# Two-layer modulated transformer: cached attention, then retention, each with an MLP

A Trainium2 kernel in raw Bass for eight cores, and a series of changes to it. Each change is traced through the code, then its result is given.

The kernel keeps the activations of three 512-token tiles in `xT` and the normalised bf16 copy in `hT`, and runs layer 0 (attention over cached and new keys) and then layer 1 (retention), each followed by an MLP. Weight blocks enter a stream in the order in which `wblk` is called, and `prefetch` loads them into four slots of `wsl`, which `release` returns. `mod_blk` turns a weight block into four columns of `modT`; with `spread=True` its 32 matmuls and its `fin` wait in `tiny_q` and are popped between other matmuls or by `drain`. `S.op` and `S.dma` keep the last writer and the readers of each `Buf` and wait on semaphore counts before an instruction is issued. The QKV phase is a pipeline of 30 items with stages `s0` to `s4`, and the `NX` table adds further work after some of its steps.

## The inputs

The reference program's inputs, by name, type and shape, before any split over the cores:

~~~text
x_prompt: float32 [16, 256, 1024]
x_sample: float32 [8, 1024, 1024]
cache_k: float32 [8, 1, 512, 2, 128]
cache_v: float32 [8, 1, 512, 2, 128]
state_ret: float32 [8, 1, 2, 4, 256, 256]
c: float32 [8, 1024]
c_ctx: float32 [1024]
w_mod: float32 [2, 1024, 6144]
b_mod: float32 [2, 6144]
norm_g: float32 [2, 2, 1024]
attn_w_qkv: float32 [1, 1024, 1536]
attn_q_norm: float32 [1, 128]
attn_k_norm: float32 [1, 128]
attn_w_o: float32 [1, 1024, 1024]
ret_w_qkvg: float32 [1, 1024, 4096]
ret_decay_logit: float32 [1, 2, 4]
ret_gn_w: float32 [1, 1024]
ret_w_o: float32 [1, 1024, 1024]
mlp_w1: float32 [2, 1024, 4096]
mlp_w2: float32 [2, 4096, 1024]
final_norm_g: float32 [1024]
~~~

## The kernel

This version passes the check below. Parts that the changes do not touch are left out, as marked.

~~~python
import numpy as np
import concourse.bass as bass
import concourse.mybir as mybir
from concourse.bass_utils import run_bass_kernel_spmd
F32 = mybir.dt.float32
BF16 = mybir.dt.bfloat16
I32 = mybir.dt.int32
AF = mybir.ActivationFunctionType
ALU = mybir.AluOpType
NCORES = 8
D = 1024
NT = 1536
EPS = 1e-6
NSLOT = 4
SAME_ENGINE_SYNC = True
class Buf:
    __slots__ = ("name", "w", "r", "sem", "nd", "excl")
    def __init__(self, name, sem=None):
        self.name = name
        self.excl = False
        self.w = None
        self.r = []
        self.sem = sem
        self.nd = 0
class Eng:
    def __init__(self, name, eng, sem, is_pe=False):
        self.name = name
        self.eng = eng
# ... lines 29 to 33 left out
class Sched:
# ... lines 35 to 40 left out
    def add_engine(self, name, eng, is_pe=False):
        sem = self.nc.alloc_semaphore(name=f"sem_{name}")
# ... lines 43 to 46 left out
    def dma_buf(self, name):
        sem = self.nc.alloc_semaphore(name=f"dsem_{name}")
        self.sems["d:" + name] = sem
        return Buf(name, sem="d:" + name)
    def _wait(self, e, deps):
# ... lines 52 to 57 left out
        for k, v in best.items():
            if e.seen.get(k, 0) < v:
                e.eng.wait_ge(self.sems[k], v)
                e.seen[k] = v
    @staticmethod
    def _deps(reads, writes):
        deps = []
        for b in reads:
# ... lines 66 to 73 left out
        return deps
    def op(self, ename, fn, reads=(), writes=(), inc=True):
        e = self.engs[ename]
        self._wait(e, self._deps(reads, writes))
        ins = fn()
        tok = (e.name, e.count + 1)
# ... lines 80 to 91 left out
        return ins
    def dma(self, qname, out, in_, reads=(), writes=(), chan=None, arena=True):
        e = self.engs[qname]
        self._wait(e, self._deps(reads, writes))
        cb = chan if chan is not None else (list(writes) + list(reads))[0]
        assert cb.sem is not None, cb.name
        ins = e.eng.dma_start(out=out, in_=in_)
        ins.then_inc(self.sems[cb.sem], 16)
        cb.nd += 1
        tok = (cb.sem, 16 * cb.nd)
        for b in writes:
            b.w = tok
            b.r = []
        for b in reads:
            b.r.append(tok)
        (self.dma_toks if arena else self.other_toks).append(tok)
        return ins
# ... lines 109 to 132 left out
    def next(self):
        x = self.items[self.i % len(self.items)]
        self.i += 1
        return x
class Blk:
    def __init__(self, parts):
        self.parts = parts
        self.slot = None
        self.buf = None
        self.idx = None
def run_pipeline(items, offsets):
# ... lines 144 to 153 left out
    return out
def pipeline_steps(items, offsets):
    out = []
    n = len(items)
    if n == 0:
        return out
    for s_ in range(n + max(offsets)):
        cur = []
        for k, off in enumerate(offsets):
            i = s_ - off
            if 0 <= i < n and items[i][k] is not None:
                cur.append(items[i][k])
        out.append(cur)
    return out
def build(nsteps=None, dbg=False):
    nc = bass.Bass("TRN2", target_bir_lowering=False)
    S = Sched(nc)
# ... lines 171 to 175 left out
    def din(name, shape):
        return nc.dram_tensor(name, shape, F32, kind="ExternalInput").ap()
    def dout(name, shape):
        return nc.dram_tensor(name, shape, F32, kind="ExternalOutput").ap()
# ... lines 180 to 193 left out
    xT = nc.alloc_sbuf_tensor("xT", [128, 3, 8, 512], F32)
    hT = nc.alloc_sbuf_tensor("hT", [128, 8, NT], BF16)
    wsl = nc.alloc_sbuf_tensor("wsl", [128, NSLOT, 4096], BF16)
    sqr = nc.alloc_sbuf_tensor("sqr", [128, 4, 512], BF16)
    rsr = nc.alloc_sbuf_tensor("rsr", [128, 4, 512], F32)
    tmr = nc.alloc_sbuf_tensor("tmr", [128, 3, 512], F32)
    identf = nc.alloc_sbuf_tensor("identf", [128, 128], F32)
    identb = nc.alloc_sbuf_tensor("identb", [128, 128], BF16)
    onesb = nc.alloc_sbuf_tensor("onesb", [128, 128], BF16)
    PTb = nc.alloc_sbuf_tensor("PTb", [128, 128], BF16)
    modT = nc.alloc_sbuf_tensor("modT", [128, 2, 48, 2], F32)
    cst = nc.alloc_sbuf_tensor("cst_sb", [128, 170], F32)
# ... lines 206 to 212 left out
    gsT = nc.alloc_sbuf_tensor("gsT", [128, 2, 2, 8, 2], F32)
    scT = nc.alloc_sbuf_tensor("scT", [128, 8, 2], BF16)
    Lt = nc.alloc_sbuf_tensor("Lt", [128, 8], F32)
    nLt = nc.alloc_sbuf_tensor("nLt", [128, 8], F32)
    dk = nc.alloc_sbuf_tensor("dk", [128, 2, 2, 4], F32)
    bB = nc.alloc_sbuf_tensor("bB", [128, 4], F32)
    mhalf = nc.alloc_sbuf_tensor("mhalf", [128, 2], F32)
    ln16 = nc.alloc_sbuf_tensor("ln16", [128, 1], F32)
    cdt = nc.alloc_sbuf_tensor("cdt", [128, 8], F32)
    maskt = nc.alloc_sbuf_tensor("maskt", [128, 4, 384], F32)
    smallt = nc.alloc_sbuf_tensor("smallt", [128, 4, 24], F32)
    ARENA_BYTES = 74 * 1024
    arena = nc.alloc_sbuf_tensor("arena", [128, ARENA_BYTES // 2], BF16)
    ps = nc.alloc_psum_tensor("ps", [128, 8, 512], F32)
# ... lines 227 to 241 left out
    AR = Arena()
# ... lines 243 to 260 left out
    slot_bufs = [S.dma_buf(f"slot{i}") for i in range(NSLOT)]
    def mm(out, lhsT, rhs, start, stop, r, w, inc=True):
        return S.op("pe", lambda: nc.tensor.matmul(out, lhsT, rhs, start=start, stop=stop), r, w, inc)
    def tr(out, in_, ident, r, w, inc=True):
        return S.op("pe", lambda: nc.tensor.transpose(out, in_, ident), r, w, inc)
    def act(out, in_, func, r, w, bias=None, scale=None):
        kw = {}
        if bias is not None:
            kw["bias"] = bias
        if scale is not None:
            kw["scale"] = scale
        return S.op("act", lambda: nc.scalar.activation(out=out, in_=in_, func=func, **kw), r, w)
    def tt(out, in0, in1, op, r, w, eng="dve"):
        e = nc.vector if eng == "dve" else nc.gpsimd
        return S.op(eng, lambda: e.tensor_tensor(out=out, in0=in0, in1=in1, op=op), r, w)
    def ts(out, in0, s1, s2, op0, op1, r, w, eng="dve"):
        e = nc.vector if eng == "dve" else nc.gpsimd
        if op1 is None:
            return S.op(eng, lambda: e.tensor_scalar(out=out, in0=in0, scalar1=s1, scalar2=None, op0=op0), r, w)
        return S.op(eng, lambda: e.tensor_scalar(out=out, in0=in0, scalar1=s1, scalar2=s2, op0=op0, op1=op1), r, w)
    def stt(out, in0, scalar, in1, op0, op1, r, w):
        return S.op("dve", lambda: nc.vector.scalar_tensor_tensor(out=out, in0=in0, scalar=scalar, in1=in1, op0=op0, op1=op1), r, w)
    def cp(eng, out, in_, r, w):
        if eng == "act":
            return act(out, in_, AF.Copy, r, w)
        e = nc.vector if eng == "dve" else nc.gpsimd
        return S.op(eng, lambda: e.tensor_copy(out, in_), r, w)
# ... lines 288 to 292 left out
    stream_pos = [0]
    def mkblk(parts):
        b = Blk(parts)
        b.idx = len(stream)
# ... lines 297 to 301 left out
    def prefetch():
        while stream_pos[0] < min(len(stream), hold[0]) and len(free_slots) > reserve[0]:
# ... lines 304 to 309 left out
            stream_pos[0] += 1
    def ensure(blk):
        prefetch()
        assert blk.slot is not None, blk.idx
    def release(blk):
        free_slots.append(blk.slot)
        prefetch()
    def v8(flat):
        return flat.rearrange("p (k n) -> p k n", k=8)
    def wblk(src):
        return mkblk([(lambda f: f[:, 0:src.shape[1]], src)])
    b_id = Buf("ident")
# ... lines 322 to 364 left out
        def f():
            S.dma("sp", xT[:, t], d_xT[:, t], writes=[b_xT[kc][t] for kc in range(8)], chan=b_xd[t],
                  arena=False)
        return f
    tiny_q = []
    def drain():
        while tiny_q:
            tiny_q.pop(0)()
    def mod_blk(l, hb, bank=None, spread=False):
        blk = wblk(d_wmod[l, hb])
        def emit():
            ensure(blk)
            sv = v8(wsl[:, blk.slot, :])
            bk = 7 if spread else (bank_ring.next() if bank is None else bank)
            ops = []
            for oc in range(4):
                for kc in range(8):
                    ops.append(lambda oc=oc, kc=kc: mm(ps[:, bk, oc * 2:oc * 2 + 2], sv[:, kc, oc * 128:(oc + 1) * 128], scT[:, kc, :],
                                                       kc == 0, kc == 7, [blk.buf, b_const], [b_ps[bk]], inc=(kc == 7)))
            def fin():
                w = hb // 2
                c0 = hb * 4
                pv = ps[:, bk, 0:8].rearrange("p (c n) -> p c n", n=2)
                for n in range(2):
                    tt(modT[:, l, c0:c0 + 4, n], pv[:, :, n], bmodt[:, l, c0:c0 + 4], ALU.add, [b_ps[bk], b_const], [b_mod[l][w]])
                release(blk)
                if hb in (3, 9):
                    wn = 0 if hb == 3 else 1
                    wsc = 1 if hb == 3 else 4
                    for n in range(2):
                        stt(gsT[:, l, wn, :, n], modT[:, l, wsc * 8:wsc * 8 + 8, n], 1.0, ngt[:, l, wn, :], ALU.add, ALU.mult,
                            [b_mod[l][wsc], b_const], [b_gs[l][wn]])
            if spread:
                tiny_q.extend(ops)
                tiny_q.append(fin)
            else:
                for o_ in ops:
                    o_()
                fin()
        return emit
    def sq_any():
        u = sq_ring.next()
        return sqr[:, u, :], b_sq[u]
    def tm_any():
        u = tm_ring.next()
        return tmr[:, u, :], b_tm[u]
    def tile_norm(l, wn, t, sqv=None, c0=0, w=512):
        n = 1 if t < 2 else 0
        wsh = 0 if wn == 0 else 3
        sl = slice(t * 512 + c0, t * 512 + c0 + w)
        cs = slice(c0, c0 + w)
        ru = t + 1
        sqs = {}
        def sq(kc):
            def f():
                sqs[kc] = (hT[:, kc, sl], b_hT[kc][t]) if sqv is None else sqv()
                act(sqs[kc][0], xT[:, t, kc, cs], AF.Square, [b_xT[kc][t]], [sqs[kc][1]])
            return f
        def ones():
            bk = bank_ring.next()
            for kc in range(8):
                mm(ps[:, bk, 0:w], onesb[:], sqs[kc][0], kc == 0, kc == 7, [sqs[kc][1], b_id], [b_ps[bk]], inc=(kc == 7))
            act(rsr[:, ru, cs], ps[:, bk, 0:w], AF.Ln, [b_ps[bk], b_id], [b_rs[ru]], bias=epsb[:, 0:1], scale=1.0 / D)
            act(rsr[:, ru, cs], rsr[:, ru, cs], AF.Exp, [b_rs[ru]], [b_rs[ru]], scale=-0.5)
        def xm(kcs):
            def f():
                for kc in kcs:
                    u = tm_ring.next()
                    tt(tmr[:, u, :], xT[:, t, kc, cs], rsr[:, ru, cs], ALU.mult, [b_xT[kc][t], b_rs[ru]], [b_tm[u]])
                    g_ = gsT[:, l, wn, kc, n:n + 1]; sh = modT[:, l, wsh * 8 + kc, n:n + 1]
                    if kc != 3:
                        act(hT[:, kc, sl], tmr[:, u, :], AF.Identity, [b_tm[u], b_gs[l][wn], b_mod[l][wsh]], [b_hT[kc][t]], bias=sh, scale=g_)
                    else:
                        ts(hT[:, kc, sl], tmr[:, u, :], g_, sh, ALU.mult, ALU.add, [b_tm[u], b_gs[l][wn], b_mod[l][wsh]], [b_hT[kc][t]])
            return f
        def xf(kcs):
            def f():
                for kc in kcs:
                    x_ = xT[:, t, kc, cs]; xb = b_xT[kc][t]
                    stt(x_, x_, fngt[:, kc:kc + 1], rsr[:, ru, cs], ALU.mult, ALU.mult, [xb, b_rs[ru], b_const], [xb])
                k0 = kcs[0]
                S.dma("sp", o_yT[:, t, k0:k0 + 2, cs], xT[:, t, k0:k0 + 2, cs], reads=[b_xT[k][t] for k in kcs], chan=b_xd[t])
            return f
        body = xm if l is not None else xf
        return sq, [ones] + [body((2 * i, 2 * i + 1)) for i in range(4)]
    def tile_proj(lhs, rhs, resid, norms, parts=((0, 0, 512), (1, 0, 512), (2, 0, 512))):
        out = []
        prev = []
        for (t, c0, w), nm in zip(parts, norms):
            for oc in range(8):
                def grp(oc=oc, t=t, c0=c0, w=w, nm=nm):
                    bk = bank_ring.next()
                    for c in range(8):
                        la, lb = lhs(c, oc); ra, rb = rhs(c, t)
# ... lines 459 to 465 left out
        return out, prev
    def mix(groups, extra, start):
        out = []
        ex = list(extra)
# ... lines 470 to 474 left out
    def proj_ws(blk, nchunk, kcn, slot_view, rhs_fn, rhs_bufs_fn, evac_fn, tiles=(0, 1, 2), after_tile=None):
        ensure(blk)
        sv = slot_view(wsl[:, blk.slot, :])
        def grp(oc, t):
            bk = bank_ring.next()
            for kc in range(kcn):
# ... lines 481 to 500 left out
    def tsl(t):
        return slice(t * 512, (t + 1) * 512)
    A = {}
    def attn_alloc():
# ... lines 505 to 517 left out
        A["b_kT"] = [[Buf(f"kT{h}_{r}") for r in range(4)] for h in range(2)]
        A["b_V"] = [Buf(f"V{r}") for r in range(4)]
        A["b_V1"] = Buf("Vone")
        A["b_P"] = [Buf(f"P{u}") for u in range(8)]
        A["b_tab"] = S.dma_buf("atab"); A["b_tabc"] = S.dma_buf("atabc")
        A["b_qn"] = [Buf(f"qn{i}") for i in range(4)]
        A["b_scr"] = [S.dma_buf(f"scr{i}") for i in range(4)]
        A["b_ntm"] = [Buf(f"ntm{i}") for i in range(2)]
        A["b_ckb"] = S.dma_buf("ckb")
        A["b_cvb"] = S.dma_buf("cvb"); A["b_cvc"] = S.dma_buf("cvc"); A["b_V0"] = Buf("V0")
        A["P_ring"] = Ring(list(range(4, 12)) + list(range(4))); A["qn_ring"] = Ring(range(4)); A["t1_ring"] = Ring([(tmr[:, 0, :], b_tm[0]), (tmr[:, 1, :], b_tm[1]), (A["t1c"], Buf("t1c"))])
        A["main_ring"] = Ring([0, 1, 2, 3]); A["aux_ring"] = Ring([4, 5, 6])
        A["ntm_ring"] = Ring([(A["scr"][:, i * 512:(i + 1) * 512], A["b_ntm"][i]) for i in range(2)]
                             + [(maskt[:].rearrange("p a n -> p (a n)")[:, i * 512:(i + 1) * 512], b_early[i]) for i in range(3)])
        A["t2_ring"] = Ring([(tmr[:, 2, :], [b_tm[2]]), (A["P"][:, 4 * 512:6 * 512].bitcast(F32), [A["b_P"][4], A["b_P"][5]])])
        rq2 = A["P"][:, 6 * 512:8 * 512].bitcast(F32)
        A["rq_ring"] = Ring([(rsr[:, 0, :], [b_rs[0]]), (rq2, [A["b_P"][6], A["b_P"][7]]), (A["rq3"], [Buf("rq3")])])
    def attn_vone():
        S.op("pool", lambda: nc.gpsimd.memset(A["V"][:, :, :, 128:130], 1.0), [], [A["b_V1"]])
    def attn_tab():
        S.dma("sp", A["cos"], d_cosA[:, :], writes=[A["b_tabc"]])
        S.dma("sp", A["sin"], d_sinA[:, :], writes=[A["b_tab"]])
    def attn_cache():
        S.dma("pool", A["kT"][:, :, 0:512], d_ckT[:, :, :], writes=[A["b_kT"][0][0], A["b_kT"][1][0]], chan=A["b_ckb"])
        for hh in range(2):
            S.dma("pool", A["V"][:, 0:4, hh, 0:128], d_cv[:, hh * 128:(hh + 1) * 128].rearrange("(c p) n -> p c n", p=128),
                  writes=[A["b_V"][0] if hh else A["b_V0"]], chan=A["b_cvb"] if hh else A["b_cvc"])
    def qk_items(blk, heads, is_k):
        items = []
        gcol = 1 if is_k else 0
        for (oc, hd) in heads:
            for t in range(3):
                st = {}
                sl = tsl(t)
                def s0(oc=oc, t=t, st=st, sl=sl):
                    ensure(blk)
                    sv = v8(wsl[:, blk.slot, :])
                    bk = A["main_ring"].next()
                    st["bk"] = bk
                    for kc in range(8):
                        mm(ps[:, bk, :], sv[:, kc, oc * 128:(oc + 1) * 128], hT[:, kc, sl], kc == 0, kc == 7,
                           [blk.buf, b_hT[kc][t]], [b_ps[bk]], inc=(kc == 7))
                        if tiny_q and kc < 7:
                            tiny_q.pop(0)()
                    u = sq_ring.next()
                    st["sq"] = u
                    act(sqr[:, u, :], ps[:, bk, :], AF.Square, [b_ps[bk]], [b_sq[u]])
                def s1(st=st):
                    u = st["sq"]
                    b2 = A["aux_ring"].next()
                    mm(ps[:, b2, :], onesb[:], sqr[:, u, :], True, True, [b_sq[u], b_id], [b_ps[b2]])
                    rq, rqb = A["rq_ring"].next()
                    st["rq"] = (rq, rqb)
                    act(rq, ps[:, b2, :], AF.Ln, [b_ps[b2], b_id], rqb, bias=epsb[:, 0:1], scale=1.0 / 128)
                    act(rq, rq, AF.Exp, rqb, rqb, scale=-0.5)
                def s2(hd=hd, t=t, st=st, sl=sl):
                    bk = st["bk"]
                    rq, rqb = st["rq"]
# ... lines 576 to 583 left out
                    else:
# ... lines 585 to 589 left out
                        S.dma("sp", o_nkT[hd], kn32, reads=ub, chan=A["b_scr"][hd])
                def s3(t=t, st=st, sl=sl):
                    if t >= 2:
                        return
# ... lines 594 to 599 left out
                    tt(t1, A["qn"][:, qi, :], A["cos"][:, sl], ALU.mult, [A["b_qn"][qi], A["b_tabc"]], [t1b], eng="pool")
                def s4(hd=hd, t=t, st=st, sl=sl):
                    if t >= 2:
                        return
                    b3 = st["b3"]; t1, t1b = st["t1"]
                    t2, t2b = A["t2_ring"].next()
                    tt(t2, ps[:, b3, :], A["sin"][:, sl], ALU.mult, [b_ps[b3], A["b_tab"]], t2b)
                    if is_k:
                        dst = A["kT"][:, hd, 512 + t * 512:512 + (t + 1) * 512]; db = A["b_kT"][hd][1 + t]
                    else:
                        dst = A["qT"][:, hd, sl]; db = A["b_qT"][hd][t]
                    tt(dst, t1, t2, ALU.add, [t1b] + t2b, [db], eng=("pool" if hd % 2 else "dve"))
                items.append([s0, s1, s2, s3, s4, t])
        return items
    def v_group(blk, tc):
        def f():
            ensure(blk)
            sv = v8(wsl[:, blk.slot, :])
            nvst = maskt[:].rearrange("p a n -> p (a n)")[:, 0:1024].rearrange("p (j c) -> p j c", j=4)
            t = tc // 4
            bk = A["aux_ring"].next()
            for kc in range(8):
                mm(ps[:, bk, 0:256], hT[:, kc, tc * 128:(tc + 1) * 128], sv[:, kc, 256:512], kc == 0, kc == 7,
                   [blk.buf, b_hT[kc][t]], [b_ps[bk]], inc=(kc == 7))
                if tiny_q and kc < 7:
                    tiny_q.pop(0)()
            if tc < 8:
                cp("dve", A["V"][:, 4 + tc, :, 0:128], ps[:, bk, 0:256].rearrange("p (h n) -> p h n", h=2), [b_ps[bk]], [A["b_V"][1 + t]])
                return
            cp("dve", nvst[:, tc - 8, :], ps[:, bk, 0:256], [b_ps[bk]], [b_early[0], b_early[1]])
            cp("act", A["V"][:, 4 + tc, :, 0:128], nvst[:, tc - 8, :].rearrange("p (h n) -> p h n", h=2), [b_early[0], b_early[1]], [A["b_V"][3]])
            if tc == 11:
                S.dma("sp", o_nv.rearrange("(j p) c -> p j c", p=128), nvst, reads=[b_early[0], b_early[1]], chan=A["b_scr"][2])
        return f
    def attention_steps():
        long_ = [dict(h=h, t=t, q0=t * 512, qn=512, kcs=list(range(12))) for t in range(2) for h in range(8)]
        short = [dict(h=h, t=2, q0=1024 + pbi * 256, qn=512, kcs=[12 + 2 * pbi, 13 + 2 * pbi], pair=True) for pbi in range(2) for h in range(0, 8, 2)]
        items = []
        for i, it in enumerate(long_):
            items.append(it)
            if i >= 1 and i % 2 and short:
                items.append(short.pop(0))
            if i == 12 and short:
                items.append(short.pop(0))
        assert not short
        s_ring = Ring([0, 2])
# ... lines 646 to 651 left out
        def kbuf(kvh, kc):
# ... lines 653 to 656 left out
            return A["b_kT"][kvh][3]
        def vbuf(kc):
            if kc < 4:
                return A["b_V"][0]
            if kc < 12:
                return A["b_V"][1 + (kc - 4) // 4]
            return A["b_V"][3]
# ... lines 664 to 670 left out
        def att_begin():
            toks = lambda bs: [tk for b in bs for tk in b.r + ([b.w] if b.w else [])]
            A["b_P24"] = list(A["b_P"])
            for i in range(16):
                b = Buf(f"P24_{i}")
                b.r = toks([A["b_tabc"], A["b_tab"]] if i < 8 else A["b_scr"] + A["b_ntm"])
                A["b_P24"].append(b)
        def S_step(it, j, kcs):
            def f():
                h = it["h"]; kvh = h // 4
                bk = s_ring.next()
                qv, qb = qview(it)
                for i, kc in enumerate(kcs):
                    mm(pv2(ps[:, bk + i, :], it), A["kT"][:, kvh, kc * 128:(kc + 1) * 128], qv, True, True, [kbuf(kvh, kc)] + qb, [b_ps[bk + i]])
                    if tiny_q:
                        tiny_q.pop(0)()
                u = A["P_ring"].next()
                it["st"][j] = u
                act(A["P24"][:, u * 1024:(u + 1) * 1024].rearrange("p (b n) -> p b n", b=2), ps[:, bk:bk + 2, :], AF.Exp, [b_ps[bk], b_ps[bk + 1]],
                    [A["b_P24"][2 * u], A["b_P24"][2 * u + 1]], scale=128.0 ** -0.5)
            return f
        def PV_part(it, lo, hi):
            def f():
                kvh = it["h"] // 4
                nk_ = len(it["kcs"])
                for x in range(lo, hi):
                    qc, i = divmod(x, nk_)
                    if qc % 2 == 0 and i == 0:
                        it["acc", qc // 2] = acc_ring.next()
                    ob = it["acc", qc // 2]
                    o0 = (qc % 2) * 129
                    u = it["st"][i - i % 2]
                    kc = it["kcs"][i]
                    p0 = u * 1024 + (i % 2) * 512 + qc * 128
                    mm(ps[:, ob, o0:o0 + 129], A["P24"][:, p0:p0 + 128], A["V"][:, kc, kvh, 0:129], i == 0, i == nk_ - 1,
                       [vbuf(kc), A["b_V0"], A["b_V1"], A["b_P24"][2 * u + i % 2]], [b_ps[ob]], inc=(i == nk_ - 1 or x == hi - 1))
                    if tiny_q and x % 4 == 3:
                        tiny_q.pop(0)()
                    if i == nk_ - 1 and qc % 2 == 1:
                        a = qc // 2
                        if a == 0:
                            it["on"] = A["on_ring"].next()
                        oi = it["on"]
                        ov = ps[:, ob, 0:258].rearrange("p (c n) -> p c n", n=129)
                        su = small_ring.next()
                        rc = smallt[:, su, 0:2]
                        S.op("dve", lambda ov=ov, rc=rc: nc.vector.reciprocal(rc, ov[:, :, 128]), [b_ps[ob]], [b_small[su]])
                        tt(A["qn"][:, oi, a * 256:(a + 1) * 256].rearrange("p (c n) -> p c n", c=2), ov[:, :, 0:128],
                           rc.unsqueeze(2).broadcast_to([128, 2, 128]), ALU.mult, [b_ps[ob], b_small[su]], [A["b_on"][oi][a]])
                        late.append((pos[0], F_part(it, a)))
            return f
        def F_part(it, a):
            def f():
                h = it["h"]; q0 = it["q0"]; oi = it["on"]
                ob = it["acc", a]
                pb = ps[:, ob, 384:512].bitcast(BF16)
                for c in range(2):
                    qc = 2 * a + c
                    tr(pb[:, c * 128:(c + 1) * 128], A["qn"][:, oi, qc * 128:(qc + 1) * 128], identb[:], [A["b_on"][oi][a], b_id], [b_ps[ob]], inc=(c == 1))
                if it.get("pair"):
                    dst = hT[:, h + a, q0:q0 + 256]; db = b_hT[h + a][2]
                else:
                    dst = hT[:, h, q0 + a * 256:q0 + (a + 1) * 256]; db = b_hT[h][it["t"]]
                cp("dve", dst, pb, [b_ps[ob]], [db])
# ... lines 735 to 738 left out
            def f():
                while late and (n == 0 or late[0][0] + 2 <= n):
                    late.pop(0)[1]()
# ... lines 742 to 753 left out
        LAG = 6
        out = [att_begin, on_begin]
        n = len(micro)
        for i in range(n + LAG):
            if i < n:
                out.append(S_step(*micro[i]))
            if i >= LAG:
                out.append(F_due(i))
                out.append(lambda i=i: pos.__setitem__(0, i))
                out.append(parts[i - LAG])
        return out, F_due(0)
    def resid_evac(l, wg, oc_base):
        def f(oc, t, bk, c0=0, w=512):
            n = 1 if t < 2 else 0
            o = oc_base + oc
            x_ = xT[:, t, o, c0:c0 + w]
            stt(x_, ps[:, bk, 0:w], modT[:, l, wg * 8 + o, n:n + 1], x_, ALU.mult, ALU.add,
                [b_ps[bk], b_mod[l][wg], b_xT[o][t]], [b_xT[o][t]])
        return f
    M = {}
    def mlp_alloc():
        AR.reset()
        bank_ring.items = list(range(7))
        M["h1"] = AR.bf(8 * 4 * 512).rearrange("p (u k n) -> p u k n", u=8, k=4)
        M["rt"] = AR.f32(4 * 512).rearrange("p (r n) -> p r n", r=4)
        M["b_h1"] = [Buf(f"h1_{u}") for u in range(8)]
        M["b_rt"] = [Buf(f"rt{u}") for u in range(4)]
        M["h1_ring"] = Ring(range(8)); M["rt_ring"] = Ring(range(4))
    def mlp_steps(l, extras, head_tail, norms, parts=None):
        steps = []
        units = {}
        def w1_step(g):
            blk = wblk(d_w1[l, g])
            def f():
                us = [M["h1_ring"].next() for _ in range(3)]
                units[g] = us
                def ev(oc, t, bk):
                    r = M["rt_ring"].next()
                    act(M["rt"][:, r, :], ps[:, bk, :], AF.Relu, [b_ps[bk]], [M["b_rt"][r]])
                    tt(M["h1"][:, us[t], oc, :], M["rt"][:, r, :], M["rt"][:, r, :], ALU.mult, [M["b_rt"][r]], [M["b_h1"][us[t]]])
                if g > 0:
                    proj_ws(blk, 4, 8, v8, lambda kc, t: hT[:, kc, tsl(t)], lambda kc, t: [b_hT[kc][t]], ev)
                    return
                ensure(blk)
                sv = v8(wsl[:, blk.slot, :])
                def grp(oc, t):
                    bk = bank_ring.next()
                    for kc in range(8):
                        mm(ps[:, bk, :], sv[:, kc, oc * 128:(oc + 1) * 128], hT[:, kc, tsl(t)], kc == 0, kc == 7, [blk.buf, b_hT[kc][t]], [b_ps[bk]],
                           inc=(kc == 7))
                    ev(oc, t, bk)
                for p_ in mix([lambda oc=oc, t=t: grp(oc, t) for t in range(3) for oc in range(4)], head_tail, 1):
                    p_()
                release(blk)
            return blk, f
        def w2_step(g):
            blk = wblk(d_w2[l, g])
            def f():
                us = units[g]
                proj_ws(blk, 8, 4, lambda fl: fl.rearrange("p (k n) -> p k n", k=4), lambda kc, t: M["h1"][:, us[t], kc, :],
                        lambda kc, t: [M["b_h1"][us[t]]], resid_evac(l, 5, 0))
# ... lines 815 to 837 left out
        steps.append(w1_step(1)[1])
        steps.append(drain)
        for g in range(6):
            steps.append(w2_step(g)[1])
            steps.append(w1_step(g + 2)[1])
            if g >= 1:
                pop_extra()
        while ex:
            pop_extra()
        steps.append(drain)
        out, tail = w2_last()
        steps.extend(out)
        return steps, tail
    def wblk_placeholder():
        return None
    R = {}
    def steal_slot():
        R["slot"] = free_slots.pop(0)
        reserve[0] = 0
    def give_slot():
        b = slot_bufs[R["slot"]]
        b.r = b.r + [tk for x in R["b_qf"] + R["b_qb"] for tk in x.r + ([x.w] if x.w else [])]
        free_slots.append(R["slot"])
# ... lines 861 to 892 left out
    def ret_alloc():
# ... lines 894 to 897 left out
        for x in R["b_qf"] + R["b_qb"]:
            x.r = list(b.r); x.w = b.w
    def ret_rcs():
        S.dma("sp", R["rcs"], d_rcs[:, :], writes=[R["b_rcs"]] + [b for _, b in sqx], chan=R["b_rcs"])
        S.dma("sp", R["rowi"], d_rconst[:, 768:1024], writes=[R["b_rowi"]])
        sm_load(0)
# ... lines 904 to 906 left out
    def ret_head(h):
# ... lines 908 to 927 left out
                def f():
                    if i == 0:
                        ensure(blkA)
                        st["pr"] = R["pair"].next()
                    sv = v8(wsl[:, blkA.slot, :])
                    bk = st["pr"] + i
                    for kc in range(8):
                        mm(ps[:, bk, :], sv[:, kc, (oc0 + i) * 128:(oc0 + i + 1) * 128], hT[:, kc, tsl(t)], kc == 0, kc == 7,
                           [blkA.buf, b_hT[kc][t]], [b_ps[bk]], inc=(kc == 7))
                    if i == 1:
                        ev()
# ... lines 939 to 962 left out
                def f():
                    if i == 0:
                        ensure(blkB)
                        st["pr"] = R["pair"].next()
                    sv = v8(wsl[:, blkB.slot, :])
                    bk = st["pr"] + i
                    for j in range(2):
                        tok = t * 512 + (2 * i + j) * 128
                        for kc in range(8):
                            mm(ps[:, bk, j * 256:(j + 1) * 256], hT[:, kc, tok:tok + 128], sv[:, kc, 0:256], kc == 0, kc == 7,
                               [blkB.buf, b_hT[kc][t]], [b_ps[bk]], inc=(kc == 7))
                    if i == 1:
                        pr = st["pr"]
                        src = ps[:, pr:pr + 2, :].rearrange("p b (j n) -> p b j n", j=2)
                        cp("act", dst.rearrange("p (b j) n -> p b j n", b=2), src, [b_ps[pr], b_ps[pr + 1]], [R["b_v"][t]])
# ... lines 978 to 982 left out
                def f():
                    if i == 0:
                        ensure(blkB)
                        st["pr"] = R["pair"].next()
                    sv = v8(wsl[:, blkB.slot, :])
                    bk = st["pr"] + i
                    for kc in range(8):
                        mm(ps[:, bk, :], sv[:, kc, (2 + i) * 128:(3 + i) * 128], hT[:, kc, tsl(t)], kc == 0, kc == 7,
                           [blkB.buf, b_hT[kc][t]], [b_ps[bk]], inc=(kc == 7))
                    if i == 1:
                        pr = st["pr"]
                        act(R["G"][:, 2 * h:2 * h + 2, tsl(t)], ps[:, pr:pr + 2, :], AF.Silu, [b_ps[pr], b_ps[pr + 1]], [R["b_G"][h][t]])
                return f
            return [piece(0), piece(1)]
        def kT(t):
# ... lines 998 to 1023 left out
            return f
        def upd_mm(d, slot, vsrc, vb):
            bk = R["core"].next()
            for kk in range(2):
# ... lines 1028 to 1031 left out
        def upd(i):
            def f():
                for d in range(2):
                    c = i if d == 0 else 3 - i
                    bk = upd_mm(d, c - d, R["v"][:, 2 * c:2 * c + 2, :], R["b_v"][c // 2])
                    c2 = c + 1 if d == 0 else c - 1
                    pv = ps[:, bk, :].rearrange("p (k n) -> p k n", k=2)
                    stt(R["Sm"][:, d], R["Sm"][:, d], cdt[:, 4 * d + h:4 * d + h + 1], pv, ALU.mult, ALU.add, [b_ps[bk], b_ret, R["b_Sm"][d]],
                        [R["b_Sm"][d]])
                    cp("act", R["snap"][:, d, c2], R["Sm"][:, d], [R["b_Sm"][d]], [R["b_snap"][d][c2]])
            return f
        def updP(s_, d):
            def f():
                bk = upd_mm(d, s_, R["vP"][:, 2 * s_:2 * s_ + 2, :], R["b_v"][2])
                u = R["stage"].i % 3
                sg, sgb = R["stage"].next()
                cp("dve" if d else "act", sg, ps[:, bk, :], [b_ps[bk]], [sgb])
                S.dma("sp", o_ns[s_, d, h], sg, reads=[sgb], chan=R["b_ns"][u])
            return f
        def core(c, t, lat):
            st = {}
            if lat:
                qs, ks_, vs = R["q"], R["k"], R["v"]
                tok = c * 256; vc = 2 * c; gt = c * 256
            else:
                qs, ks_, vs = R["qP"], R["kP"], R["vP"]
                tok = c * 256; vc = 2 * c; gt = 1024 + c * 256
            def c0():
                bk = R["core"].next()
                for jj in range(2):
# ... lines 1062 to 1140 left out
    def ret_out_steps(norms):
        blkO = [wblk(d_wro[i]) for i in range(2)]
        def sv(c):
            return wsl[:, blkO[c // 4].slot, :].rearrange("p (k n) -> p k n", k=4)[:, c % 4, :]
        def prep(i):
            def f():
                ensure(blkO[i])
                for c in range(4 * i, 4 * i + 4):
                    ts(sv(c), sv(c), gnwt[:, c:c + 1], None, ALU.mult, None, [blkO[i].buf, b_const], [blkO[i].buf])
# ... lines 1150 to 1164 left out
    epsb = nc.alloc_sbuf_tensor("epsb", [128, 1], F32)
# ... lines 1166 to 1168 left out
    def snap(name):
        return lambda: snaps.__setitem__(name, S.snapshot())
    def wsnap(name, pe=True):
        def f():
            for e in S.engs.values():
                if pe or not e.is_pe:
                    S._wait(e, snaps[name])
        return f
    def n0_sq(t, kcs, engs):
        def f():
            for kc in kcs:
                x_ = xT[:, t, kc, :]; h_ = hT[:, kc, tsl(t)]
                if engs[kc % len(engs)] == "act":
                    act(h_, x_, AF.Square, [b_xT[kc][t]], [b_hT[kc][t]])
                else:
                    tt(h_, x_, x_, ALU.mult, [b_xT[kc][t]], [b_hT[kc][t]], eng=engs[kc % len(engs)])
        return f
    n0_ru = {}
    def n0_stat(t):
        def f():
            bk = A["aux_ring"].next()
            for kc in range(8):
                mm(ps[:, bk, :], onesb[:], hT[:, kc, tsl(t)], kc == 0, kc == 7, [b_hT[kc][t], b_id], [b_ps[bk]], inc=(kc == 7))
            ru = nrs_ring.next()
            n0_ru[t] = ru
            act(rsr[:, ru, :], ps[:, bk, :], AF.Ln, [b_ps[bk], b_id], [b_rs[ru]], bias=epsb[:, 0:1], scale=1.0 / D)
            act(rsr[:, ru, :], rsr[:, ru, :], AF.Exp, [b_rs[ru]], [b_rs[ru]], scale=-0.5)
        return f
    n0_tm = {}
    def n0_xr(t, kcs, engs):
        def f():
            for kc in kcs:
                if t == 0:
                    q_ = A["qT"].rearrange("p h n -> p (h n)")[:, kc * 1024:(kc + 1) * 1024].bitcast(F32)
                    bb = [A["b_qT"][i // 3][i % 3] for i in (2 * kc, 2 * kc + 1)]
                else:
                    q_, b_ = A["ntm_ring"].next()
                    bb = [b_]
                n0_tm[t, kc] = (q_, bb)
                ru = n0_ru[t]
                tt(q_, xT[:, t, kc, :], rsr[:, ru, :], ALU.mult, [b_xT[kc][t], b_rs[ru]], bb, eng=engs[kc % len(engs)])
        return f
    def n0_md(t, kcs, on_act=False):
        n = 1 if t < 2 else 0
        def f():
            for kc in kcs:
                q_, bb = n0_tm[t, kc]
                g_ = gsT[:, 0, 0, kc, n:n + 1]; sh = modT[:, 0, kc, n:n + 1]
                if on_act or kc % 2 == 0:
                    act(hT[:, kc, tsl(t)], q_, AF.Identity, bb + [b_gs[0][0], b_mod[0][0]], [b_hT[kc][t]], bias=sh, scale=g_)
                else:
                    ts(hT[:, kc, tsl(t)], q_, g_, sh, ALU.mult, ALU.add, bb + [b_gs[0][0], b_mod[0][0]], [b_hT[kc][t]])
        return f
    def attn_hold_off():
        hold[0] = 10 ** 6
        attn_cache()
        prefetch()
    MODB = {hb: mod_blk(0, hb) for hb in (0, 2, 1, 3)}
# ... lines 1227 to 1233 left out
    def dma_mid():
        S.wait_tokens("sp", [slot_bufs[3].w])
        attn_tab()
    def dma_x2():
        S.wait_tokens("sp", [bq0.buf.w])
        x_dma(1)()
        S.wait_tokens("sp", [bq1.buf.w])
        x_dma(2)()
    steps.append(dma_front)
# ... lines 1243 to 1253 left out
    steps.append(n0_md(0, range(8)))
    marks['attn_alloc'] = len(steps)
    qitems = qk_items(bq0, [(i, i) for i in range(4)], False) + qk_items(bq1, [(i, 4 + i) for i in range(4)], False) \
        + qk_items(bkv, [(0, 0), (1, 1)], True)
    qitems = sorted(qitems, key=lambda it: it[5])
    NX = {}
    for t, b_ in ((1, 4), (2, 13)):
        for i in range(4):
            NX[b_ + i] = [n0_sq(t, (2 * i, 2 * i + 1), ("act",))]
        NX[b_ + 4] = [n0_stat(t)]
        if t == 1:
            NX[b_] = []
            NX[b_ + 1] = []
            NX[b_ + 2] = [n0_sq(t, (0, 1, 2), ("act",))]
            NX[b_ + 3] = [n0_sq(t, (3, 4, 5), ("act",))]
            NX[b_ + 4] = [n0_sq(t, (6, 7), ("act",)), n0_stat(t)]
        NX[b_ + 5] = [n0_xr(t, (0, 1, 2), ("dve",)), n0_md(t, (0, 1, 2), True), n0_xr(t, (3, 4, 5), ("dve",)), n0_md(t, (3, 4, 5), True),
                      n0_xr(t, (6, 7), ("dve",)), n0_md(t, (6, 7), True)]
    def rebank():
        A["main_ring"].items = [4, 5, 6]
        A["aux_ring"].items = [7]
        drain()
    att, att_last = attention_steps()
    exq = [mod_blk(0, hb, spread=True) for hb in range(4, 4 + 2)]
    NX.setdefault(8, []).append(attn_hold_off)
    for i, s_ in enumerate((9, 10, 11, 12, 14, 15, 16, 18, 20, 21, 22, 23)):
        NX.setdefault(s_, []).append(v_group(bkv, i))
    for i, e_ in enumerate(exq):
        NX.setdefault((12, 21)[i], []).extend([drain, e_])
    NX.setdefault(23, []).append(rebank)
    NX.setdefault(24, []).append(lambda: release(bq0))
    NX.setdefault(25, []).extend(att[0:2])
    NX.setdefault(28, []).append(lambda: release(bq1))
    NX.setdefault(30, []).append(lambda: release(bkv))
    for i in range(6):
        NX.setdefault(26 + i, []).append(att[2 + i])
    for s_, cur in enumerate(pipeline_steps([(it[0], it[1], it[2], it[4], it[3]) for it in qitems], [0, 1, 2, 4, 3])):
        steps.extend(cur)
        if s_ in NX:
            steps.extend(NX[s_])
    marks['qkv_done'] = len(steps)
    att = att[8:]
    ex0 = [mod_blk(0, hb, spread=True) for hb in range(6, 12)] + [mod_blk(1, hb, spread=True) for hb in range(0)]
    stride = max(1, len(att) // 8)
    for i, f in enumerate(att):
        steps.append(f)
        if ex0 and i % stride == stride - 1:
            steps.append(ex0.pop(0))
    steps.extend(ex0)
    steps.append(drain)
    marks['attn_done'] = len(steps)
    steps.append(snap("s1"))
    def sqx_init():
# ... lines 1307 to 1317 left out
    steps.append(lambda: bank_ring.__setattr__("i", 0))
    steps.extend(out[:2])
    steps.append(att_last)
    steps.extend(out[2:])
    steps.append(lambda: (release(bwo[0]), release(bwo[1])))
    marks['l0_mixer_done'] = len(steps)
    steps.append(wsnap("s1", False))
    steps.append(mlp_alloc)
    rp = setup_ret_pieces()
    ret_layout()
    rest = [(1, hb) for hb in range(0, 10)]
    extras0 = [[rest.pop(0)], [rest.pop(0)]]
    for i in range(5):
        k_ = len(rest) // (5 - i)
        extras0.append(rest[:k_] + [rp[i]])
        del rest[:k_]
    extras0.append([lambda: ret_rcs()])
    out, tail10 = mlp_steps(0, extras0, tail01, [tile_norm(1, 0, t) for t in range(3)])
    steps.extend(out)
    marks['l0_done'] = len(steps)
    steps.append(snap("s2"))
    steps.append(wsnap("s2", False))
    steps.append(steal_slot)
    steps.append(ret_alloc)
    items = [(1.5 + 0.5 * i, 2, f) for i, f in enumerate(tail10)]
    for h in range(4):
        items.extend(ret_head(h))
# ... lines 1345 to 1364 left out
_CACHE = {}
def _rope_tables():
# ... lines 1367 to 1376 left out
    P = np.zeros((128, 128), np.float32)
# ... lines 1378 to 1382 left out
    PT = np.ascontiguousarray(P.T)
# ... lines 1384 to 1397 left out
_DK = np.concatenate([np.arange(0, 64), np.arange(128, 192), np.arange(64, 128), np.arange(192, 256)])
_IDK = np.argsort(_DK)
def _pl(v):
# ... lines 1401 to 1404 left out
    return np.ascontiguousarray(r)
def kernel(x_prompt, x_sample, cache_k, cache_v, state_ret, c, c_ctx, w_mod, b_mod, norm_g, attn_w_qkv, attn_q_norm,
           attn_k_norm, attn_w_o, ret_w_qkvg, ret_decay_logit, ret_gn_w, ret_w_o, mlp_w1, mlp_w2, final_norm_g):
    f = lambda a: np.ascontiguousarray(np.asarray(a, dtype=np.float32))
# ... lines 1409 to 1453 left out
~~~

## The check

Each version is built for the chip and then run in the instruction-level simulator with its race detector on. The run must end, and the outputs must be finite and agree with the reference within bounds. A version can fail by a data race (a PSUM bank conflict among them), a semaphore race, a deadlock, NaN or inf, wrong values, a read of memory that it has not written, or a refusal by the build. The simulator fills memory that was never written with NaN and refuses most reads of bytes that still belong to an earlier tile.

## Change 1, to the kernel above

~~~diff
--- before.py
+++ after.py
@@ -524,7 +524,7 @@
         A["b_scr"] = [S.dma_buf(f"scr{i}") for i in range(4)]
         A["b_ntm"] = [Buf(f"ntm{i}") for i in range(2)]
         A["b_ckb"] = S.dma_buf("ckb")
-        A["b_cvb"] = S.dma_buf("cvb"); A["b_cvc"] = S.dma_buf("cvc"); A["b_V0"] = Buf("V0")
+        A["b_cvb"] = S.dma_buf("cvb")
         A["P_ring"] = Ring(list(range(4, 12)) + list(range(4))); A["qn_ring"] = Ring(range(4)); A["t1_ring"] = Ring([(tmr[:, 0, :], b_tm[0]), (tmr[:, 1, :], b_tm[1]), (A["t1c"], Buf("t1c"))])
         A["main_ring"] = Ring([0, 1, 2, 3]); A["aux_ring"] = Ring([4, 5, 6])
         A["ntm_ring"] = Ring([(A["scr"][:, i * 512:(i + 1) * 512], A["b_ntm"][i]) for i in range(2)]
@@ -540,8 +540,8 @@
     def attn_cache():
         S.dma("pool", A["kT"][:, :, 0:512], d_ckT[:, :, :], writes=[A["b_kT"][0][0], A["b_kT"][1][0]], chan=A["b_ckb"])
         for hh in range(2):
-            S.dma("pool", A["V"][:, 0:4, hh, 0:128], d_cv[:, hh * 128:(hh + 1) * 128].rearrange("(c p) n -> p c n", p=128),
-                  writes=[A["b_V"][0] if hh else A["b_V0"]], chan=A["b_cvb"] if hh else A["b_cvc"])
+            S.dma("pool", A["V"][:, 0:4, hh, 0:128], d_cv[:, hh * 128:(hh + 1) * 128].rearrange("(c p) n -> p c n", p=128), writes=[A["b_V"][0]],
+                  chan=A["b_cvb"])
     def qk_items(blk, heads, is_k):
         items = []
         gcol = 1 if is_k else 0
@@ -703,7 +703,7 @@
                     kc = it["kcs"][i]
                     p0 = u * 1024 + (i % 2) * 512 + qc * 128
                     mm(ps[:, ob, o0:o0 + 129], A["P24"][:, p0:p0 + 128], A["V"][:, kc, kvh, 0:129], i == 0, i == nk_ - 1,
-                       [vbuf(kc), A["b_V0"], A["b_V1"], A["b_P24"][2 * u + i % 2]], [b_ps[ob]], inc=(i == nk_ - 1 or x == hi - 1))
+                       [vbuf(kc), A["b_V1"], A["b_P24"][2 * u + i % 2]], [b_ps[ob]], inc=(i == nk_ - 1 or x == hi - 1))
                     if tiny_q and x % 4 == 3:
                         tiny_q.pop(0)()
                     if i == nk_ - 1 and qc % 2 == 1:
@@ -1261,12 +1261,6 @@
         for i in range(4):
             NX[b_ + i] = [n0_sq(t, (2 * i, 2 * i + 1), ("act",))]
         NX[b_ + 4] = [n0_stat(t)]
-        if t == 1:
-            NX[b_] = []
-            NX[b_ + 1] = []
-            NX[b_ + 2] = [n0_sq(t, (0, 1, 2), ("act",))]
-            NX[b_ + 3] = [n0_sq(t, (3, 4, 5), ("act",))]
-            NX[b_ + 4] = [n0_sq(t, (6, 7), ("act",)), n0_stat(t)]
         NX[b_ + 5] = [n0_xr(t, (0, 1, 2), ("dve",)), n0_md(t, (0, 1, 2), True), n0_xr(t, (3, 4, 5), ("dve",)), n0_md(t, (3, 4, 5), True),
                       n0_xr(t, (6, 7), ("dve",)), n0_md(t, (6, 7), True)]
     def rebank():
@@ -1274,12 +1268,12 @@
         A["aux_ring"].items = [7]
         drain()
     att, att_last = attention_steps()
-    exq = [mod_blk(0, hb, spread=True) for hb in range(4, 4 + 2)]
-    NX.setdefault(8, []).append(attn_hold_off)
-    for i, s_ in enumerate((9, 10, 11, 12, 14, 15, 16, 18, 20, 21, 22, 23)):
+    exq = [mod_blk(0, hb, spread=True) for hb in range(4, 4 + 4)]
+    NX.setdefault(6, []).append(attn_hold_off)
+    for i, s_ in enumerate((9, 10, 11, 12, 15, 16, 19, 20, 20, 21, 22, 23)):
         NX.setdefault(s_, []).append(v_group(bkv, i))
     for i, e_ in enumerate(exq):
-        NX.setdefault((12, 21)[i], []).extend([drain, e_])
+        NX.setdefault((7, 11, 15, 19)[i], []).extend([drain, e_])
     NX.setdefault(23, []).append(rebank)
     NX.setdefault(24, []).append(lambda: release(bq0))
     NX.setdefault(25, []).extend(att[0:2])
@@ -1293,7 +1287,7 @@
             steps.extend(NX[s_])
     marks['qkv_done'] = len(steps)
     att = att[8:]
-    ex0 = [mod_blk(0, hb, spread=True) for hb in range(6, 12)] + [mod_blk(1, hb, spread=True) for hb in range(0)]
+    ex0 = [mod_blk(0, hb, spread=True) for hb in range(8, 12)] + [mod_blk(1, hb, spread=True) for hb in range(2)]
     stride = max(1, len(att) // 8)
     for i, f in enumerate(att):
         steps.append(f)
@@ -1325,7 +1319,7 @@
     steps.append(mlp_alloc)
     rp = setup_ret_pieces()
     ret_layout()
-    rest = [(1, hb) for hb in range(0, 10)]
+    rest = [(1, hb) for hb in range(2, 10)]
     extras0 = [[rest.pop(0)], [rest.pop(0)]]
     for i in range(5):
         k_ = len(rest) // (5 - i)
~~~

The change puts both cached-V loads on `b_V[0]` and `b_cvb`, drops the special `n0_sq` timing, moves `attn_hold_off` and some `v_group` steps, and shifts modulation blocks to earlier steps. Two things are to be checked: whether each modulation block gets a slot in stream order and is emitted once before its `modT` readers, and whether PV matmuls reading `b_V[0]` wait for both cached-V loads.

`mod_blk` calls `wblk` when it is built. `exq` holds (0,4) to (0,7), `ex0` holds (0,8) to (0,11), (1,0) and (1,1), and `rest` holds (1,2) to (1,9): no block twice. `attn_hold_off` at step 6 lifts `hold` before step 7. Each cached-V load adds 16 on `b_cvb`, so `b_V[0].w` asks for 32, which only both loads reach. Both places hold.

The `v_group` tuple names step 20 twice. Item 17, query head 7 of tile 1, runs `s3` in step 20 and `s4` in step 21, where `s4` reads `ps[:, b3, :]`. `s0` turns through banks 0 to 3, each held until `s2`, and spread modulation owns 7, so that product lies in `aux_ring`'s banks 4, 5 and 6. Between them, two `v_group` draws and item 20's `s1`, which precedes `s4`, write all three. No read of the product is recorded yet, so `b_ps` holds nothing back.

`s4` thus multiplies `A["sin"]` by a sum of 128 unnormalised squares. `S_step` applies `Exp` to the resulting scores without subtracting a maximum, and it overflows.

Verdict: it produces NaN or inf.

Result: the version produced NaN or inf.

~~~text
NonfiniteError: dt.float32@ps_set:[[4096, 128], [1, 1024]]_acted has 13262 nonfinite elements, 10.11810302734375%
~~~

## Change 2, to the kernel above

~~~diff
--- before.py
+++ after.py
@@ -524,7 +524,7 @@
         A["b_scr"] = [S.dma_buf(f"scr{i}") for i in range(4)]
         A["b_ntm"] = [Buf(f"ntm{i}") for i in range(2)]
         A["b_ckb"] = S.dma_buf("ckb")
-        A["b_cvb"] = S.dma_buf("cvb"); A["b_cvc"] = S.dma_buf("cvc"); A["b_V0"] = Buf("V0")
+        A["b_cvb"] = S.dma_buf("cvb")
         A["P_ring"] = Ring(list(range(4, 12)) + list(range(4))); A["qn_ring"] = Ring(range(4)); A["t1_ring"] = Ring([(tmr[:, 0, :], b_tm[0]), (tmr[:, 1, :], b_tm[1]), (A["t1c"], Buf("t1c"))])
         A["main_ring"] = Ring([0, 1, 2, 3]); A["aux_ring"] = Ring([4, 5, 6])
         A["ntm_ring"] = Ring([(A["scr"][:, i * 512:(i + 1) * 512], A["b_ntm"][i]) for i in range(2)]
@@ -540,8 +540,8 @@
     def attn_cache():
         S.dma("pool", A["kT"][:, :, 0:512], d_ckT[:, :, :], writes=[A["b_kT"][0][0], A["b_kT"][1][0]], chan=A["b_ckb"])
         for hh in range(2):
-            S.dma("pool", A["V"][:, 0:4, hh, 0:128], d_cv[:, hh * 128:(hh + 1) * 128].rearrange("(c p) n -> p c n", p=128),
-                  writes=[A["b_V"][0] if hh else A["b_V0"]], chan=A["b_cvb"] if hh else A["b_cvc"])
+            S.dma("pool", A["V"][:, 0:4, hh, 0:128], d_cv[:, hh * 128:(hh + 1) * 128].rearrange("(c p) n -> p c n", p=128), writes=[A["b_V"][0]],
+                  chan=A["b_cvb"])
     def qk_items(blk, heads, is_k):
         items = []
         gcol = 1 if is_k else 0
@@ -703,7 +703,7 @@
                     kc = it["kcs"][i]
                     p0 = u * 1024 + (i % 2) * 512 + qc * 128
                     mm(ps[:, ob, o0:o0 + 129], A["P24"][:, p0:p0 + 128], A["V"][:, kc, kvh, 0:129], i == 0, i == nk_ - 1,
-                       [vbuf(kc), A["b_V0"], A["b_V1"], A["b_P24"][2 * u + i % 2]], [b_ps[ob]], inc=(i == nk_ - 1 or x == hi - 1))
+                       [vbuf(kc), A["b_V1"], A["b_P24"][2 * u + i % 2]], [b_ps[ob]], inc=(i == nk_ - 1 or x == hi - 1))
                     if tiny_q and x % 4 == 3:
                         tiny_q.pop(0)()
                     if i == nk_ - 1 and qc % 2 == 1:
@@ -1261,12 +1261,6 @@
         for i in range(4):
             NX[b_ + i] = [n0_sq(t, (2 * i, 2 * i + 1), ("act",))]
         NX[b_ + 4] = [n0_stat(t)]
-        if t == 1:
-            NX[b_] = []
-            NX[b_ + 1] = []
-            NX[b_ + 2] = [n0_sq(t, (0, 1, 2), ("act",))]
-            NX[b_ + 3] = [n0_sq(t, (3, 4, 5), ("act",))]
-            NX[b_ + 4] = [n0_sq(t, (6, 7), ("act",)), n0_stat(t)]
         NX[b_ + 5] = [n0_xr(t, (0, 1, 2), ("dve",)), n0_md(t, (0, 1, 2), True), n0_xr(t, (3, 4, 5), ("dve",)), n0_md(t, (3, 4, 5), True),
                       n0_xr(t, (6, 7), ("dve",)), n0_md(t, (6, 7), True)]
     def rebank():
@@ -1274,12 +1268,12 @@
         A["aux_ring"].items = [7]
         drain()
     att, att_last = attention_steps()
-    exq = [mod_blk(0, hb, spread=True) for hb in range(4, 4 + 2)]
-    NX.setdefault(8, []).append(attn_hold_off)
+    exq = [mod_blk(0, hb, spread=True) for hb in range(4, 4 + 4)]
+    NX.setdefault(6, []).append(attn_hold_off)
     for i, s_ in enumerate((9, 10, 11, 12, 14, 15, 16, 18, 20, 21, 22, 23)):
         NX.setdefault(s_, []).append(v_group(bkv, i))
     for i, e_ in enumerate(exq):
-        NX.setdefault((12, 21)[i], []).extend([drain, e_])
+        NX.setdefault((7, 11, 15, 19)[i], []).extend([drain, e_])
     NX.setdefault(23, []).append(rebank)
     NX.setdefault(24, []).append(lambda: release(bq0))
     NX.setdefault(25, []).extend(att[0:2])
@@ -1293,7 +1287,7 @@
             steps.extend(NX[s_])
     marks['qkv_done'] = len(steps)
     att = att[8:]
-    ex0 = [mod_blk(0, hb, spread=True) for hb in range(6, 12)] + [mod_blk(1, hb, spread=True) for hb in range(0)]
+    ex0 = [mod_blk(0, hb, spread=True) for hb in range(8, 12)] + [mod_blk(1, hb, spread=True) for hb in range(2)]
     stride = max(1, len(att) // 8)
     for i, f in enumerate(att):
         steps.append(f)
@@ -1325,13 +1319,7 @@
     steps.append(mlp_alloc)
     rp = setup_ret_pieces()
     ret_layout()
-    rest = [(1, hb) for hb in range(0, 10)]
-    extras0 = [[rest.pop(0)], [rest.pop(0)]]
-    for i in range(5):
-        k_ = len(rest) // (5 - i)
-        extras0.append(rest[:k_] + [rp[i]])
-        del rest[:k_]
-    extras0.append([lambda: ret_rcs()])
+    extras0 = [[(0, 10)], [(0, 11)]] + [[(1, 2 * i), (1, 2 * i + 1), rp[i]] for i in range(5)] + [[lambda: ret_rcs()]]
     out, tail10 = mlp_steps(0, extras0, tail01, [tile_norm(1, 0, t) for t in range(3)])
     steps.extend(out)
     marks['l0_done'] = len(steps)
~~~

The change tracks both cached-V loads with `b_V[0]` and `b_cvb`, moves modulation blocks and `attn_hold_off` to earlier steps, and replaces the `rest` list with a fixed `extras0`. Two things are to be checked: whether PV matmuls reading `b_V[0]` wait for both loads, and whether every `modT` chunk, over `exq`, `ex0` and `extras0`, holds its right value at each read.

The two loads in `attn_cache` write `A["V"][:, 0:4, hh, 0:128]` for `hh` 0 and 1. Both name `b_V[0]` and the channel `b_cvb`, so `cb.nd` becomes 1 and then 2, and `b_V[0].w` ends at count 32. Each load adds 16, and the Trainium skill's DMA page says that only the full count means that all data landed. A PV matmul with `kc < 4` lists `vbuf(kc)`, which is `A["b_V"][0]`, so it waits for both loads.

`exq` emits (0,4) to (0,7) at steps 7, 11, 15 and 19, and `rebank` drains whatever is left at step 23. `ex0` adds (0,8) to (0,11), (1,0) and (1,1), drained before `attn_done`. `extras0` has eight lists, as before, covering (0,10), (0,11) and (1,0) to (1,9), and `while ex:` with `drain` finishes them before `w2_last`.

Four blocks therefore run twice. Each repeat multiplies the same weights by the same `scT` and adds the same `bmodt`, so it stores equal values. For (0,10) and (0,11) the readers in `resid_evac` and the `tt` in `fin` both run on DVE under `b_mod[0][5]`.

Verdict: it passes the check.

Result: the version passed the check.

## Change 3, on top of change 2

~~~diff
--- before.py
+++ after.py
@@ -611,13 +611,13 @@
                     tt(dst, t1, t2, ALU.add, [t1b] + t2b, [db], eng=("pool" if hd % 2 else "dve"))
                 items.append([s0, s1, s2, s3, s4, t])
         return items
-    def v_group(blk, tc):
-        def f():
-            ensure(blk)
-            sv = v8(wsl[:, blk.slot, :])
-            nvst = maskt[:].rearrange("p a n -> p (a n)")[:, 0:1024].rearrange("p (j c) -> p j c", j=4)
+    def v_proj(blk):
+        ensure(blk)
+        sv = v8(wsl[:, blk.slot, :])
+        nvst = A["scr"][:, 1024:2048].rearrange("p (j c) -> p j c", j=4)
+        for tc in range(12):
             t = tc // 4
-            bk = A["aux_ring"].next()
+            bk = bank_ring.next()
             for kc in range(8):
                 mm(ps[:, bk, 0:256], hT[:, kc, tc * 128:(tc + 1) * 128], sv[:, kc, 256:512], kc == 0, kc == 7,
                    [blk.buf, b_hT[kc][t]], [b_ps[bk]], inc=(kc == 7))
@@ -1263,31 +1263,16 @@
         NX[b_ + 4] = [n0_stat(t)]
         NX[b_ + 5] = [n0_xr(t, (0, 1, 2), ("dve",)), n0_md(t, (0, 1, 2), True), n0_xr(t, (3, 4, 5), ("dve",)), n0_md(t, (3, 4, 5), True),
                       n0_xr(t, (6, 7), ("dve",)), n0_md(t, (6, 7), True)]
-    def rebank():
-        A["main_ring"].items = [4, 5, 6]
-        A["aux_ring"].items = [7]
-        drain()
-    att, att_last = attention_steps()
-    exq = [mod_blk(0, hb, spread=True) for hb in range(4, 4 + 4)]
-    NX.setdefault(6, []).append(attn_hold_off)
-    for i, s_ in enumerate((9, 10, 11, 12, 14, 15, 16, 18, 20, 21, 22, 23)):
-        NX.setdefault(s_, []).append(v_group(bkv, i))
-    for i, e_ in enumerate(exq):
-        NX.setdefault((7, 11, 15, 19)[i], []).extend([drain, e_])
-    NX.setdefault(23, []).append(rebank)
-    NX.setdefault(24, []).append(lambda: release(bq0))
-    NX.setdefault(25, []).extend(att[0:2])
-    NX.setdefault(28, []).append(lambda: release(bq1))
-    NX.setdefault(30, []).append(lambda: release(bkv))
-    for i in range(6):
-        NX.setdefault(26 + i, []).append(att[2 + i])
-    for s_, cur in enumerate(pipeline_steps([(it[0], it[1], it[2], it[4], it[3]) for it in qitems], [0, 1, 2, 4, 3])):
+    NX[19] = [attn_hold_off]
+    for s_, cur in enumerate(pipeline_steps([it[:5] for it in qitems], [0, 1, 2, 3, 4])):
         steps.extend(cur)
         if s_ in NX:
             steps.extend(NX[s_])
+    steps.append(lambda: v_proj(bkv))
+    steps.append(lambda: (release(bq0), release(bq1), release(bkv)))
     marks['qkv_done'] = len(steps)
-    att = att[8:]
-    ex0 = [mod_blk(0, hb, spread=True) for hb in range(8, 12)] + [mod_blk(1, hb, spread=True) for hb in range(2)]
+    att, att_last = attention_steps()
+    ex0 = [mod_blk(0, hb, spread=True) for hb in range(4, 10)]
     stride = max(1, len(att) // 8)
     for i, f in enumerate(att):
         steps.append(f)
@@ -1319,7 +1304,13 @@
     steps.append(mlp_alloc)
     rp = setup_ret_pieces()
     ret_layout()
-    extras0 = [[(0, 10)], [(0, 11)]] + [[(1, 2 * i), (1, 2 * i + 1), rp[i]] for i in range(5)] + [[lambda: ret_rcs()]]
+    rest = [(1, hb) for hb in range(2, 10)]
+    extras0 = [[rest.pop(0)], [rest.pop(0)]]
+    for i in range(5):
+        k_ = len(rest) // (5 - i)
+        extras0.append(rest[:k_] + [rp[i]])
+        del rest[:k_]
+    extras0.append([lambda: ret_rcs()])
     out, tail10 = mlp_steps(0, extras0, tail01, [tile_norm(1, 0, t) for t in range(3)])
     steps.extend(out)
     marks['l0_done'] = len(steps)
~~~

The change turns `v_group` into one `v_proj` call after the QKV pipeline, starts attention afterwards, and redistributes the modulation blocks between `ex0` and `rest`. Two things are to be checked: whether `v_proj` writes all twelve token chunks of `A["V"]` and stores `o_nv`, and whether `ex0` and `rest` together produce every `modT` chunk that later steps read.

`v_proj` loops with `for tc in range(12):`, but the body keeps the lines of `v_group`. Under `if tc < 8:` stands the `cp("dve", A["V"][:, 4 + tc, :, 0:128], ...)` and then a bare `return`. At `tc` = 0 that branch is taken, so chunk 4 is written and the function ends. Chunks 5 to 15 receive no projection, and the `o_nv` store under `tc == 11` is never reached.

`attn_cache` fills chunks 0 to 3, and `attn_vone` writes only columns 128:130. The first long item has `kcs=list(range(12))`, so its matmul at `i` = 5 reads `A["V"][:, 5, kvh, 0:129]`: 128 columns that nothing wrote, and one column of ones. `b_V[1]` already has a writer from `tc` = 0, so the wait passes and the read breaks there.

A second fault follows. `ex0` holds (0,4) to (0,9) and `rest` holds (1,2) to (1,9), so (0,10), (0,11), (1,0) and (1,1) are in neither list. The first reader of (0,10) and (0,11) is `resid_evac(l, 5, 0)` in the layer-0 MLP, which comes after attention.

Verdict: it reads memory that it has not written, or goes out of bounds.

Result: the version read memory that it had not written, or went out of bounds.

~~~text
RuntimeError: Attempt to read data for sbuf tensor arena (id: 29) accessed memory that's partially uninitialized
~~~

## Change 4, on top of change 2

~~~diff
--- before.py
+++ after.py
@@ -430,9 +430,9 @@
             def f():
                 for kc in kcs:
                     u = tm_ring.next()
-                    tt(tmr[:, u, :], xT[:, t, kc, cs], rsr[:, ru, cs], ALU.mult, [b_xT[kc][t], b_rs[ru]], [b_tm[u]])
+                    tt(tmr[:, u, :], xT[:, t, kc, cs], rsr[:, ru, cs], ALU.mult, [b_xT[kc][t], b_rs[ru]], [b_tm[u]], eng=("pool" if kc % 2 else "dve"))
                     g_ = gsT[:, l, wn, kc, n:n + 1]; sh = modT[:, l, wsh * 8 + kc, n:n + 1]
-                    if kc != 3:
+                    if kc % 2:
                         act(hT[:, kc, sl], tmr[:, u, :], AF.Identity, [b_tm[u], b_gs[l][wn], b_mod[l][wsh]], [b_hT[kc][t]], bias=sh, scale=g_)
                     else:
                         ts(hT[:, kc, sl], tmr[:, u, :], g_, sh, ALU.mult, ALU.add, [b_tm[u], b_gs[l][wn], b_mod[l][wsh]], [b_hT[kc][t]])
@@ -1319,7 +1319,13 @@
     steps.append(mlp_alloc)
     rp = setup_ret_pieces()
     ret_layout()
-    extras0 = [[(0, 10)], [(0, 11)]] + [[(1, 2 * i), (1, 2 * i + 1), rp[i]] for i in range(5)] + [[lambda: ret_rcs()]]
+    rest = [(1, hb) for hb in range(2, 10)]
+    extras0 = [[rest.pop(0)], [rest.pop(0)]]
+    for i in range(5):
+        k_ = len(rest) // (5 - i)
+        extras0.append(rest[:k_] + [rp[i]])
+        del rest[:k_]
+    extras0.append([lambda: ret_rcs()])
     out, tail10 = mlp_steps(0, extras0, tail01, [tile_norm(1, 0, t) for t in range(3)])
     steps.extend(out)
     marks['l0_done'] = len(steps)
~~~

The change moves the odd-`kc` multiplies of `xm` in `tile_norm` to Pool, splits the following scale-and-shift between ACT and DVE by parity, and rebuilds `extras0` from a `rest` list. Two things are to be checked: whether each reuse of a `tmr` slot across Pool, DVE and ACT is ordered through `b_tm`, and whether `ex0` and `rest` cover every `modT` chunk that is read.

For odd `kc`, Pool writes `tmr[:, u, :]` and ACT reads it; for even `kc`, DVE does both. Every `tt` lists `[b_tm[u]]` as its write, and the `act` or `ts` behind it lists `b_tm[u]` among its reads. The reader waits for the writer's token, and the next `tt` on that slot waits for the reader's, whichever engines they are on. Pool's operands `xT`, `rsr` and `tmr` all lie in SBUF, so the rule on the Trainium skill's PSUM page that GpSimd cannot touch PSUM is kept. The scalars `g_` and `sh` of `ts` are both F32, so they share a dtype, as two pointer scalars of one instruction must.

`exq` gives (0,4) to (0,7), and `ex0` gives (0,8) to (0,11), (1,0) and (1,1), all drained before `attn_done`. `rest` holds (1,2) to (1,9): two pops take (1,2) and (1,3), and the five passes take 1, 1, 1, 1 and 2, which uses all eight.

Block (1,2) precedes (1,3), and (1,8) precedes (1,9), so each `gsT` update finds its scale chunk written. `while ex:` and `drain` complete them before `w2_last` and the `tile_norm(1, 0, t)` steps.

Verdict: it passes the check.

Result: the version passed the check.
